# Expert phase of the trunk kernel: more groups of hidden activations computed ahead, with group 0 moved into the hand-over between gate construction and the value products

A Trainium2 kernel in raw Bass, reviewed for correctness before it was run.

## The reference

~~~python
import math
import jax
import jax.numpy as jnp
from jax import lax
import numpy as np
D_MODEL = 2048
BATCH = 1
SEQ = 512
DEPTH = 1
DEC_BATCH = 1
DEC_SEQ = 64
PAST_LEN = 128
CHUNK = 64
SC_WIDTH = 1024
SC_CONV_W = 3
DN_HEADS = 8
DN_DK = 128
DN_DV = 128
DN_CONV_W = 4
DN_QKV = DN_HEADS * (2 * DN_DK + DN_DV)
DN_VW = DN_HEADS * DN_DV
IN_SPLITS = (SC_WIDTH, SC_WIDTH, SC_WIDTH, DN_QKV, DN_VW, DN_HEADS, DN_HEADS, D_MODEL, D_MODEL)
IN_WIDTH = 3 * SC_WIDTH + DN_QKV + DN_VW + 2 * DN_HEADS + 2 * D_MODEL
PEER_HEADS = 8
PEER_NKEYS = 128
PEER_EXPERTS = PEER_NKEYS * PEER_NKEYS
PEER_QDIM = 256
PEER_HALF = PEER_QDIM // 2
PEER_TOPK = 16
PEER_BLOCK = 128
EPS = 1e-6
kernel_name = "hybrid_shortconv_gdn_peer_stream_step"
def rms_norm(x, g):
    xf = x.astype(jnp.float32)
    y = xf * lax.rsqrt(jnp.mean(xf * xf, axis=-1, keepdims=True) + EPS)
    return (y * g.astype(jnp.float32)).astype(x.dtype)
def l2_norm(x):
    return x * lax.rsqrt(jnp.sum(x * x, axis=-1, keepdims=True) + EPS)
def split_cols(a, sizes):
    out, start = [], 0
    for s in sizes:
        out.append(a[..., start:start + s])
        start += s
    return out
def causal_dwconv(x, w, buf):
    width, t = w.shape[0], x.shape[1]
    xp = jnp.concatenate([buf.astype(x.dtype), x], axis=1)
    y = xp[:, 0:t] * w[0]
    for i in range(1, width):
        y = y + xp[:, i:i + t] * w[i]
    return y, xp[:, t:]
def gated_delta_chunked(q, k, v, beta, g, s0, chunk):
    b, t, h, _ = q.shape
    dv = v.shape[-1]
    n = t // chunk
    def blocks(a):
        a = a.reshape((b, n, chunk, h) + a.shape[3:])
        return jnp.moveaxis(a, 3, 1)
    q, k, v, beta, g = (blocks(a) for a in (q, k, v, beta, g))
    gc = jnp.cumsum(g, axis=-1)
    causal = jnp.tril(jnp.ones((chunk, chunk), dtype=bool))
    eye = jnp.eye(chunk, dtype=q.dtype)
    decay = jnp.exp(jnp.where(causal, gc[..., :, None] - gc[..., None, :], -jnp.inf))
    kb = k * beta[..., None]
    lower = jnp.einsum('bhnid,bhnjd->bhnij', kb, k) * decay * (1.0 - eye)
    tmat = lax.linalg.triangular_solve(lower + eye, jnp.broadcast_to(eye, lower.shape),
                                       left_side=True, lower=True, unit_diagonal=True)
    u = jnp.einsum('bhnij,bhnje->bhnie', tmat, v * beta[..., None])
    w = jnp.einsum('bhnij,bhnjd->bhnid', tmat, kb * jnp.exp(gc)[..., None])
    qk = jnp.einsum('bhnid,bhnjd->bhnij', q, k) * decay
    qg = q * jnp.exp(gc)[..., None]
    g_last = gc[..., -1]
    kd = k * jnp.exp(g_last[..., None] - gc)[..., None]
    def step(s, xs):
        qk_i, qg_i, kd_i, u_i, w_i, gl_i = xs
        v_new = u_i - jnp.einsum('bhcd,bhde->bhce', w_i, s)
        o_i = jnp.einsum('bhcd,bhde->bhce', qg_i, s) + jnp.einsum('bhij,bhje->bhie', qk_i, v_new)
        s = s * jnp.exp(gl_i)[..., None, None] + jnp.einsum('bhcd,bhce->bhde', kd_i, v_new)
        return s, o_i
    xs = tuple(jnp.moveaxis(a, 2, 0) for a in (qk, qg, kd, u, w, g_last))
    s_fin, o = lax.scan(step, s0, xs)
    o = jnp.transpose(o, (1, 0, 3, 2, 4)).reshape(b, t, h, dv)
    return o, s_fin
def token_mixers(xn, dn_state, dn_buf, sc_buf, w_in, sc_conv_w, dn_conv_w, a_log, dt_bias,
                 dn_norm_g, w_br_sc, w_br_dn, w_o, chunk):
    b, t, _ = xn.shape
    proj = xn @ w_in
    sc_b, sc_c, sc_h, dn_qkv, dn_z, dn_beta, dn_a, gate_sc, gate_dn = split_cols(proj, IN_SPLITS)
    sc_conv, sc_buf_new = causal_dwconv(sc_c * sc_h, sc_conv_w, sc_buf)
    y_sc = (sc_b * sc_conv) @ w_br_sc
    qkv, dn_buf_new = causal_dwconv(dn_qkv, dn_conv_w, dn_buf)
    qkv = jax.nn.silu(qkv).astype(jnp.float32)
    q, k, v = split_cols(qkv, (DN_HEADS * DN_DK, DN_HEADS * DN_DK, DN_VW))
    q = l2_norm(q.reshape(b, t, DN_HEADS, DN_DK)) * (DN_DK ** -0.5)
    k = l2_norm(k.reshape(b, t, DN_HEADS, DN_DK))
    v = v.reshape(b, t, DN_HEADS, DN_DV)
    beta = jax.nn.sigmoid(dn_beta.astype(jnp.float32))
    g = -jnp.exp(a_log.astype(jnp.float32)) * jax.nn.softplus(dn_a.astype(jnp.float32) + dt_bias.astype(jnp.float32))
    o, s_new = gated_delta_chunked(q, k, v, beta, g, dn_state.astype(jnp.float32), chunk)
    z = dn_z.astype(jnp.float32).reshape(b, t, DN_HEADS, DN_DV)
    o = rms_norm(o, dn_norm_g) * jax.nn.silu(z)
    y_dn = o.reshape(b, t, DN_VW).astype(xn.dtype) @ w_br_dn
    merged = jax.nn.sigmoid(gate_sc) * y_sc + jax.nn.sigmoid(gate_dn) * y_dn
    return merged @ w_o, s_new.astype(dn_state.dtype), dn_buf_new, sc_buf_new
def peer(x, w_q, sub_keys, u_tab, v_tab):
    n = x.shape[0]
    q = (x @ w_q).reshape(n, PEER_HEADS, 2, PEER_HALF)
    s = jnp.einsum('nhpd,hpkd->nhpk', q, sub_keys).astype(jnp.float32)
    top_s, top_i = lax.top_k(s, PEER_TOPK)
    cand_s = (top_s[:, :, 0, :, None] + top_s[:, :, 1, None, :]).reshape(n, PEER_HEADS, PEER_TOPK * PEER_TOPK)
    cand_i = (top_i[:, :, 0, :, None] * PEER_NKEYS + top_i[:, :, 1, None, :]).reshape(n, PEER_HEADS, PEER_TOPK * PEER_TOPK)
    best_s, pos = lax.top_k(cand_s, PEER_TOPK)
    idx = jnp.take_along_axis(cand_i, pos, axis=-1)
    gate = jax.nn.softmax(best_s, axis=-1).astype(x.dtype)
    pad = (-n) % PEER_BLOCK
    nb = (n + pad) // PEER_BLOCK
    xp = jnp.pad(x, ((0, pad), (0, 0))).reshape(nb, PEER_BLOCK, x.shape[1])
    ip = jnp.pad(idx, ((0, pad), (0, 0), (0, 0))).reshape(nb, PEER_BLOCK, PEER_HEADS, PEER_TOPK)
    gp = jnp.pad(gate, ((0, pad), (0, 0), (0, 0))).reshape(nb, PEER_BLOCK, PEER_HEADS, PEER_TOPK)
    def block_fn(args):
        xb, ib, gb = args
        hid = jax.nn.gelu(jnp.einsum('td,thkd->thk', xb, u_tab[ib]), approximate=False)
        return jnp.einsum('thk,thkd->td', hid * gb, v_tab[ib])
    out = lax.map(block_fn, (xp, ip, gp))
    return out.reshape(nb * PEER_BLOCK, x.shape[1])[:n]
def trunk_layer(h, dn_state, dn_buf, sc_buf, norm1_g, w_in, sc_conv_w, dn_conv_w, a_log, dt_bias,
                dn_norm_g, w_br_sc, w_br_dn, w_o, norm2_g, peer_wq, peer_keys, peer_u, peer_v, chunk):
    mix, s_new, dn_buf_new, sc_buf_new = token_mixers(
        rms_norm(h, norm1_g), dn_state, dn_buf, sc_buf, w_in, sc_conv_w, dn_conv_w, a_log, dt_bias,
        dn_norm_g, w_br_sc, w_br_dn, w_o, chunk)
    h = h + mix
    b, t, d = h.shape
    h = h + peer(rms_norm(h, norm2_g).reshape(b * t, d), peer_wq, peer_keys, peer_u, peer_v).reshape(b, t, d)
    return h, s_new, dn_buf_new, sc_buf_new
def setup_inputs(seed: int = 0) -> dict:
    key = jax.random.key(seed)
    ks = jax.random.split(key, 24)
    f32 = jnp.float32
    L = DEPTH
    def nrm(k, shape, scale):
        return jax.random.normal(k, shape, f32) * scale
    dt = jnp.exp(jax.random.uniform(ks[10], (L, DN_HEADS), f32, math.log(1e-3), math.log(1e-1)))
    return {
        "x_prompt": nrm(ks[0], (BATCH, SEQ, D_MODEL), 1.0),
        "x_sample": nrm(ks[1], (DEC_BATCH, DEC_SEQ, D_MODEL), 1.0),
        "state_dn": nrm(ks[2], (L, DEC_BATCH, DN_HEADS, DN_DK, DN_DV), 0.1),
        "state_dn_conv": nrm(ks[3], (L, DEC_BATCH, DN_CONV_W - 1, DN_QKV), 1.0),
        "state_sc_conv": nrm(ks[4], (L, DEC_BATCH, SC_CONV_W - 1, SC_WIDTH), 1.0),
        "norm1_g": 1.0 + nrm(ks[5], (L, D_MODEL), 0.01),
        "w_in": nrm(ks[6], (L, D_MODEL, IN_WIDTH), D_MODEL ** -0.5),
        "sc_conv_w": nrm(ks[7], (L, SC_CONV_W, SC_WIDTH), SC_CONV_W ** -0.5),
        "dn_conv_w": nrm(ks[8], (L, DN_CONV_W, DN_QKV), DN_CONV_W ** -0.5),
        "dn_a_log": jnp.log(jax.random.uniform(ks[9], (L, DN_HEADS), f32, 1.0, 16.0)),
        "dn_dt_bias": dt + jnp.log(-jnp.expm1(-dt)),
        "dn_norm_g": 1.0 + nrm(ks[11], (L, DN_DV), 0.01),
        "w_br_sc": nrm(ks[12], (L, SC_WIDTH, D_MODEL), SC_WIDTH ** -0.5),
        "w_br_dn": nrm(ks[13], (L, DN_VW, D_MODEL), DN_VW ** -0.5),
        "w_o": nrm(ks[14], (L, D_MODEL, D_MODEL), D_MODEL ** -0.5),
        "norm2_g": 1.0 + nrm(ks[15], (L, D_MODEL), 0.01),
        "peer_wq": nrm(ks[16], (L, D_MODEL, PEER_HEADS * PEER_QDIM), D_MODEL ** -0.5),
        "peer_keys": nrm(ks[17], (L, PEER_HEADS, 2, PEER_NKEYS, PEER_HALF), PEER_HALF ** -0.5),
        "peer_u": nrm(ks[18], (L, PEER_EXPERTS, D_MODEL), D_MODEL ** -0.5),
        "peer_v": nrm(ks[19], (L, PEER_EXPERTS, D_MODEL), PEER_HEADS ** -0.5),
        "final_norm_g": 1.0 + nrm(ks[20], (D_MODEL,), 0.01),
    }
def reference(x_prompt, x_sample, state_dn, state_dn_conv, state_sc_conv, norm1_g, w_in, sc_conv_w,
              dn_conv_w, dn_a_log, dn_dt_bias, dn_norm_g, w_br_sc, w_br_dn, w_o, norm2_g, peer_wq,
              peer_keys, peer_u, peer_v, final_norm_g):
    hp, hs = x_prompt, x_sample
    dn_p, dnc_p, scc_p, dn_s, dnc_s, scc_s = [], [], [], [], [], []
    for l in range(DEPTH):
        weights = (norm1_g[l], w_in[l], sc_conv_w[l], dn_conv_w[l], dn_a_log[l], dn_dt_bias[l],
                   dn_norm_g[l], w_br_sc[l], w_br_dn[l], w_o[l], norm2_g[l], peer_wq[l], peer_keys[l],
                   peer_u[l], peer_v[l])
        zero_dn = jnp.zeros((BATCH, DN_HEADS, DN_DK, DN_DV), state_dn.dtype)
        zero_dnc = jnp.zeros((BATCH, DN_CONV_W - 1, DN_QKV), hp.dtype)
        zero_scc = jnp.zeros((BATCH, SC_CONV_W - 1, SC_WIDTH), hp.dtype)
        hp, s1, c1, c2 = trunk_layer(hp, zero_dn, zero_dnc, zero_scc, *weights, CHUNK)
        hs, s3, c3, c4 = trunk_layer(hs, state_dn[l], state_dn_conv[l], state_sc_conv[l], *weights, x_sample.shape[1])
        dn_p.append(s1); dnc_p.append(c1); scc_p.append(c2)
        dn_s.append(s3); dnc_s.append(c3); scc_s.append(c4)
    y_prompt = rms_norm(hp, final_norm_g)
    y_sample = rms_norm(hs, final_norm_g)
    return (y_prompt, y_sample, jnp.stack(dn_p), jnp.stack(dnc_p), jnp.stack(scc_p),
            jnp.stack(dn_s), jnp.stack(dnc_s), jnp.stack(scc_s))
_drawn_inputs = setup_inputs
def setup_inputs(seed=0):
    import zlib
    import numpy as np
    out = dict(_drawn_inputs(seed))
    spreads = {}
    factors = {'norm1_g': 8.677,
     'dn_norm_g': 200.0,
     'norm2_g': 196.8,
     'final_norm_g': 187.546,
     'state_sc_conv': 31.488,
     'state_dn_conv': 2.995}
    for name, (base, spread) in spreads.items():
        noise = np.random.default_rng([zlib.crc32(name.encode()), seed]).standard_normal(out[name].shape)
        drawn = base * np.exp(spread * noise) if base else spread * noise
        out[name] = jnp.asarray(drawn.astype(out[name].dtype))
    for name, factor in factors.items():
        out[name] = (out[name] * factor).astype(out[name].dtype)
    return out
~~~

## The kernel before

This version passed the check below.

Parts that the change does not touch are left out, as marked.

~~~python
import concourse.bass as bass
import numpy as np
from concourse import mybir
F32 = mybir.dt.float32
F32R = mybir.dt.float32r
U32 = mybir.dt.uint32
ALU = mybir.AluOpType
ACT = mybir.ActivationFunctionType
AX_X = mybir.AxisListType.X
D = 2048
TP, TS = 512, 64
T = TP + TS
HT = T // 2
KD = D // 128
C = 64
NCH = T // C
H = 8
HC = H * C
SCW, SC_TAPS = 1024, 3
QKV, DN_TAPS = 3072, 4
NSC, NQKV, NZ = SCW // 128, QKV // 128, 1024 // 128
DK = 128
NK = 128
TOPK = 16
HK = H * TOPK
G2 = 4
NG = NK // G2
TB = 48
NTB = T // TB
EPS = 1e-6
NEG = -1e30
LEVELS = 6
NPIECE = 8
FILL = 12
EARLY = 4
PLAIN = 4
BLOCKS = (0, 128, 256, 384, T - 128)
NBL = len(BLOCKS)
P_A = 0
N_A = NQKV + 1
P_B = P_A + 2 * N_A
P_C = P_B + 6 * NSC
P_Z = P_C + 3 * KD
P_D = P_Z + 2 * NZ
P_D2 = P_D + 2 * KD
P_E = P_D2 + KD
P_F = P_E + 2 * KD
P_G = P_F + 2 * KD
N_PIECES = P_G + 2 * 2 * G2 * NG
CONST = {}
_at = 0
# ... lines 52 to 55 left out
N_CONST = _at
VEC = {}
# ... lines 58 to 63 left out
N_VEC = _at
def trunk_program(nc, x_in, w_in, vec_in, const_in, s0_in, keys_in, y_out, sp_out, ss_out, dnc_out, scc_out,
                  qkv_d, z_d, o_d, half_d, sig_d, gates_d, hid_d):
    base = -(-nc.sbuf_base // 64) * 64
    CH = T * 4
# ... lines 69 to 111 left out
    AW = T + 2 * (DN_TAPS - 1)
# ... lines 113 to 120 left out
    SW = T + 2 * (SC_TAPS - 1)
# ... lines 122 to 184 left out
    GB = NK * TB * 4
# ... lines 186 to 196 left out
    ps = [nc.alloc_psum_tensor(f"ps{i}", [128, 2, 512], F32) for i in range(2)]
    aux = nc.alloc_psum_tensor("aux", [128, 4, 512], F32)
    raw_flat = aux[0:64, 2:4, :].rearrange("p a b -> p (a b)")[:, 0:T]
    raw_tok = raw_flat.rearrange("p (n c) -> p n c", c=C)
    names = """raw_full0 raw_full1 hi_done lo_done piece_used group_done evacuated0 evacuated1
# ... lines 202 to 211 left out
        pickT_done onehots gmat_ps gmat_out gates_kept0 gates_kept1
        gt_in0 gt_in1 hid_kept0 hid_kept1 gl_in0 gl_in1 m_done m_hi m_lo tails_kept y_kept0 y_kept1 dve_waited act_waited pe_waited""".split()
    S = {n: nc.alloc_semaphore(n) for n in names}
    def halves(t):
        return t.rearrange("p (a b) -> p a b", a=2)
    def both(slot):
        return ps[slot][:, :, 0:HT]
    def heads(t, n=C):
# ... lines 220 to 233 left out
        body(0)
        with eng.Fori(1, n) as i:
            body(i)
    EV_B = (N_A // 2 + 1, N_A // 2)
    EV_C = (EV_B[0] + 2 * NSC, EV_B[1] + NSC)
    EV_Z = (EV_C[0] + KD, EV_C[1] + KD)
    EV_D = (EV_Z[0] + NZ // 2, EV_Z[1] + NZ // 2)
    EV_D2 = (EV_D[0] + KD // 2, EV_D[1] + KD // 2)
    EV_E = (EV_D2[0] + KD // 2, EV_D2[1] + KD // 2)
    EV_F = (EV_E[0] + KD // 2, EV_E[1] + KD // 2)
    EV_G = (EV_F[0] + KD // 2, EV_F[1] + KD // 2)
    PER_G = (G2 + KD) // 2
    EV_END = (EV_G[0] + NG * PER_G, EV_G[1] + NG * PER_G)
    HPA, HPB, HPC, HPZ, HPD, HPD2, HPE, HPF, HPG = (
        p // 2 for p in (P_A, P_B, P_C, P_Z, P_D, P_D2, P_E, P_F, P_G))
    HPV = HPG + EARLY * G2
    HPS = HPV + (EARLY - 1) * 4
    EV_V = (EV_G[0] + EARLY * G2 // 2, EV_G[1] + EARLY * G2 // 2)
    EV_S = tuple(e + (EARLY - 1) * KD // 2 for e in EV_V)
    UNITS = TB // 4
    NP1 = NCH - 1
    AFTER = (0, 2, 3, 5, 6)
    block_context = nc.Block()
    block = block_context.__enter__()
    @block.sync
    def _(sp):
        def load(hp, slot):
            if not (isinstance(hp, int) and hp == 0):
                sp.wait_ge(S["lo_done"], 2 * hp + slot - 1)
            sp.dma_start(wr[slot][:, :, :].rearrange("p a n -> p (a n)"), w_in[2 * hp + slot, :, :]
                         ).then_inc(S[f"raw_full{slot}"], 16)
        def loads(hp, n, c0=0):
            for c in range(c0, c0 + n):
                load(hp + 2 + c // 2, c % 2)
# ... lines 268 to 278 left out
        def qk_stores(i):
            loads(HPA + 2 * i, 2)
            if not isinstance(i, int):
                qk_store(2 * i - 1, 1)
            loads(HPA + 2 * i + 1, 2)
            qk_store(2 * i, 0)
        peel(sp, H, qk_stores)
        qk_store(2 * H - 1, 1)
        with sp.Fori(0, H // 2) as i:
            for u in range(2):
                loads(HPA + 16 + 2 * i + u, 2)
                sp.wait_ge(S["silu_done"], 17 + 2 * i + u)
                sp.dma_start(qkv_d[:, :, 16 + 2 * i + u, :].rearrange("n p c -> p n c"),
                             sv[u][:, :].rearrange("p (n c) -> p n c", c=C)).then_inc(S[f"kept_sv{u}"], 16)
        loads(HPA + 24, 2)
        sp.dma_start(dnc_out, tail[:, :, :, :]).then_inc(S["tails_kept"], 16)
        for u in range(2):
# ... lines 296 to 302 left out
        def run(n, kind, i):
# ... lines 304 to 309 left out
            def z_store(m):
                u = m % 2
                sp.wait_ge(S[f"evacuated{u}"], EV_Z[u] + m // 2 + 1)
                sp.dma_start(z_d[m, :, :], csg[u][:, :]).then_inc(S[f"kept_z{u}"], 16)
            for k in range(FILL):
# ... lines 315 to 355 left out
        def gates_and_heads(i):
            for m in range(4):
                u = m % 2
                loads(HPD + 4 * i + m, 2)
                sp.wait_ge(S[f"evacuated{u}"], EV_D[u] + 2 * i + m // 2 + 1)
                sp.dma_start(sig_d[4 * i + m, :, :], sgd[u][:, :]).then_inc(S[f"sig_kept{u}"], 16)
        head_load(0)
# ... lines 363 to 369 left out
        def half_again(i):
            for u in range(2):
                loads(HPD2 + i, 1, u)
                if not isinstance(i, int):
                    sp.wait_ge(S["merged"], 2 * i + u - 1)
# ... lines 375 to 377 left out
        def x_again(i):
            for u in range(2):
                loads(HPE + 2 * i + u, 2)
                if not isinstance(i, int):
                    sp.wait_ge(S[f"evacuated{u}"], EV_E[u] + i)
                sp.dma_start(xr[u][:, :], x_in[:, 2 * i + u, :]).then_inc(S[f"xr_in{u}"], 16)
        peel(sp, KD // 2, x_again)
        sp.dma_start(keys[:, :, :], keys_in).then_inc(S["keys_in"], 16)
        with sp.Fori(0, KD // 2) as i:
            loads(HPF + 2 * i, 4)
        for k in range(PLAIN):
            loads(HPG + k, 2)
            sp.wait_ge(S[f"evacuated{k % 2}"], EV_G[k % 2] + k // 2 + 1)
            sp.dma_start(hid_d[k, :, :], gl[k % 2][:, :]).then_inc(S[f"hid_kept{k % 2}"], 16)
        with sp.Fori(0, NTB // 2) as i:
            for u in range(2):
                loads(HPG + PLAIN + 2 * i + u, 2)
                sp.wait_ge(S["gmat_out"], UNITS * (2 * i + u + 1))
                sp.dma_start(gates_d[:, :, 2 * i + u, :].rearrange("g p n -> p g n"),
                             gbuf[u][:, :, :].rearrange("p (g i) t -> p g (i t)", i=G2)
                             ).then_inc(S[f"gates_kept{u}"], 16)
                sp.wait_ge(S[f"evacuated{u}"], EV_G[u] + PLAIN // 2 + i + 1)
                sp.dma_start(hid_d[PLAIN + 2 * i + u, :, :], gl[u][:, :]).then_inc(S[f"hid_kept{u}"], 16)
        for u in range(2):
            sp.wait_ge(S[f"gates_kept{u}"], 16 * NTB // 2)
            sp.wait_ge(S[f"hid_kept{u}"], 16 * EARLY * G2 // 2)
        def gate_load(g, u):
            if not (isinstance(g, int) and g < 2):
                sp.wait_ge(S["m_done"], G2 * (g - 1))
            sp.dma_start(gtile[u][:, :, :, :].rearrange("p a i t -> p a (i t)"), gates_d[g, :, :, :]
                         ).then_inc(S[f"gt_in{u}"], 16)
        def hidden_load(g):
            for k in range(G2):
                if G2 * g + k >= 2:
                    sp.wait_ge(S["m_done"], G2 * g + k - 1)
                sp.dma_start(gl[k % 2][:, :], hid_d[G2 * g + k, :, :]).then_inc(S[f"gl_in{k % 2}"], 16)
        gate_load(0, 0)
        gate_load(1, 1)
        hidden_load(0)
        hidden_load(1)
        for g in range(EARLY - 1):
            gate_load(g + 2, g % 2)
            loads(HPV + 4 * g, 8)
            if g + 2 < EARLY:
                hidden_load(g + 2)
        def step(g, hp, par):
            loads(hp, 2 * G2)
            gate_load(g + 2, par)
            loads(hp + G2, 2 * G2)
        with sp.Fori(0, (NG - EARLY) // 2 - 1) as i:
            for u in range(2):
                step(EARLY - 1 + 2 * i + u, HPS + 8 * (2 * i + u), 1 - u)
        step(NG - 3, HPS + 8 * (NG - 2 - EARLY), 1)
        loads(HPS + 8 * (NG - 1 - EARLY), 16)
        loads(HPS + 8 * (NG - EARLY), 4)
        def y_store(i):
            for u in range(2):
# ... lines 435 to 450 left out
    def _(act):
        def hi(hp, slot):
            act.wait_ge(S[f"raw_full{slot}"], 16 * hp + 16)
            if not (isinstance(hp, int) and hp == 0):
                act.wait_ge(S["piece_used"], 2 * hp + slot - 1)
            act.activation(wh[slot][:, :, :], wr[slot][:, :, :], ACT.Copy).then_inc(S["hi_done"], 1)
        def his(hp, n, c0=0):
            for c in range(c0, c0 + n):
                hi(hp + 1 + c // 2, c % 2)
# ... lines 460 to 463 left out
        def norm(c):
            act.wait_ge(S["norm_ms"], c + 1)
            act.activation(rst[:, :], ms[:, :], ACT.Sqrt).then_inc(S["norm_root"], 1)
            if c < 2:
                for k in range(KD):
                    act.wait_ge(S["norm_scaled"], KD * c + k + 1)
                    act.activation(xh[:, k, :], nt[k % 2][:, :], ACT.Copy).then_inc(S["norm_hi"], 1)
        for u in range(2):
            hi(0, u)
# ... lines 473 to 478 left out
        def qkv_in(m, i, u, piece, ev, first):
            his(piece, 2)
            act.wait_ge(S["piece_used"], 2 * piece + 2)
            if first:
                act.wait_ge(S["pads_set"], 2)
# ... lines 484 to 491 left out
            act.activation(tail[:, m, :, :], ps[u][:, 1, HT - 2 * TS:HT].rearrange(
                "p (a b) -> p a b", a=2)[:, :, TS - w:TS], ACT.Copy).then_inc(S[f"evacuated{u}"], 1)
        def silu_out(m, u, out):
            act.wait_ge(S["conv_done"], m + 1)
# ... lines 496 to 527 left out
        his(HPA + 24, 2)
        act.wait_ge(S["piece_used"], P_B)
        act.activation(halves(bar[:, :]), both(0), ACT.Copy).then_inc(S["evacuated0"], 1)
        for u in range(2):
            act.wait_ge(S[f"kept_sv{u}"], 16 * H // 2)
# ... lines 533 to 546 left out
        def fill(k, kind, i):
            hp = fill_base(kind, i)
            his(hp, 1, k)
            if kind == "B":
                j = 2 * i + k // 6
                if k % 6 == 1:
                    act.wait_ge(S["evacuated1"], EV_B[1] + j)
                    act.wait_ge(S["piece_used"], 2 * hp + k + 1)
                    act.activation(halves(ctmp[:, :]), both(0), ACT.Copy).then_inc(S["evacuated0"], 1)
                if k in (6, 11):
                    j = 2 * i + k // 7
                    act.wait_ge(S["evacuated0"], EV_B[0] + 2 * j + 2)
                    act.activation(yh[:, j, :], yt[:, :], ACT.Copy).then_inc(S["sc_hi"], 1)
            if kind == "C" and k % 3 == 1:
                m = 4 * i + k // 3
                act.wait_ge(S["evacuated1"], EV_C[1] + m - 1)
                act.wait_ge(S["piece_used"], 2 * hp + k + 1)
                act.activation(halves(csg[k // 3 % 2][:, :]), both(0), ACT.Sigmoid).then_inc(S["evacuated0"], 1)
            if kind == "Z" and k % 2 == 1:
                z_out(k // 2, 2 * hp + k + 1)
        def z_out(m, used):
            u = m % 2
            act.wait_ge(S["evacuated1"], EV_Z[1])
            if m >= 2:
                act.wait_ge(S[f"kept_z{u}"], 16 * (m // 2))
            act.wait_ge(S["piece_used"], used)
            act.activation(halves(csg[u][:, :]), both(u), ACT.Silu).then_inc(S[f"evacuated{u}"], 1)
        def delta(n, kind, i):
            act.wait_ge(S["masked"], 2 * n + 1)
# ... lines 576 to 580 left out
            act.wait_ge(S["xt_ps"], n + 1)
            act.activation(yy[:, :], aux[0:64, 3, :], ACT.Copy).then_inc(S["y1_done"], 1)
            fill(1, kind, i)
            fills = {1: (2, 3), 2: (4,), 3: (5, 6), 4: (7,), 5: (8,)}
            for l in range(1, LEVELS):
                act.wait_ge(S["p_ps"], 5 * n + l)
                act.activation(pp[:, :], aux[0:64, 2, :], ACT.Copy).then_inc(S["p_copied"], 1)
                for k in fills[l]:
                    fill(k, kind, i)
            fill(9, kind, i)
            act.wait_ge(S["vn_ps"], n + 1)
            act.activation(vb[:, :, :], pair(2), ACT.Copy).then_inc(S["vn_done"], 1)
            fill(10, kind, i)
            if not (isinstance(n, int) and n == 0):
                act.wait_ge(S["o_kept"], 16 * n)
            act.wait_ge(S["o_ps"], n + 1)
            act.activation(oo[:, :], aux[:, 0, :], ACT.Copy).then_inc(S["o_copied"], 1)
            fill(11, kind, i)
        chunks(act, delta)
# ... lines 600 to 602 left out
        def gate_dn(i, m):
            u = m % 2
            his(HPD + 4 * i + m, 2)
            if not (isinstance(i, int) and m < 2):
                act.wait_ge(S[f"sig_kept{u}"], 16 * (2 * i + m // 2))
            act.wait_ge(S["piece_used"], P_D + 8 * i + 2 * m + 2)
            act.activation(halves(sgd[u][:, :]), both(u), ACT.Sigmoid).then_inc(S[f"evacuated{u}"], 1)
        act.wait_ge(S["o_kept"], 16 * NCH)
        act.wait_ge(S["sc_lo"], NSC)
        act.wait_ge(S["s_done"], NCH)
        for u in range(2):
            act.wait_ge(S[f"kept_z{u}"], 16 * NZ // 2)
            act.wait_ge(S[f"half_kept{u}"], 16 * KD // 2)
        act.wait_ge(S["piece_used"], P_Z)
        def gated(i):
            for u in range(2):
# ... lines 619 to 629 left out
            for u in range(2):
                act.wait_ge(S["go_scaled"], 2 * i + u + 1)
                act.activation(yh[:, 2 * i + u, :], gt_[u][:, :], ACT.Copy).then_inc(S["go_hi"], 1)
            gate_dn(i, 3)
        peel(act, H // 2, gated)
        def merged_hi(m):
            act.wait_ge(S["merged"], m + 1)
            act.activation(xh[:, m, :], mg[:, m, :], ACT.Copy).then_inc(S["mg_hi"], 1)
        act.wait_ge(S["piece_used"], P_D2)
        def d2(i):
            his(HPD2 + i, 1)
            if not isinstance(i, int):
                merged_hi(2 * i - 1)
            his(HPD2 + i, 1, 1)
            merged_hi(2 * i)
        peel(act, KD // 2, d2)
        merged_hi(KD - 1)
        def e(i):
            his(HPE + 2 * i, 2)
            if not isinstance(i, int):
                act.wait_ge(S["evacuated1"], EV_E[1] + i)
                square(1, 2 * i - 1, 1)
            his(HPE + 2 * i + 1, 2)
            act.wait_ge(S["evacuated0"], EV_E[0] + i + 1)
            square(1, 2 * i, 0)
        peel(act, KD // 2, e)
        act.wait_ge(S["evacuated1"], EV_F[1])
        square(1, KD - 1, 1)
        act.wait_ge(S["piece_used"], P_F)
        norm(1)
        def queries(h):
            for u in range(2):
                his(HPF + 2 * h + u, 2)
                if not isinstance(h, int):
                    act.wait_ge(S["score_ps"], h)
                act.wait_ge(S["piece_used"], P_F + 4 * h + 2 * u + 2)
                act.activation(halves(qh[u][:, :]), both(u), ACT.Copy).then_inc(S[f"evacuated{u}"], 1)
        peel(act, H, queries)
        def plain(k):
            his(HPG + k, 2)
            if k >= 2:
                act.wait_ge(S[f"hid_kept{k % 2}"], 16 * (k // 2))
            act.wait_ge(S["piece_used"], P_G + 2 * k + 2)
            act.activation(halves(gl[k % 2][:, :]), both(k % 2), ACT.Gelu).then_inc(S[f"evacuated{k % 2}"], 1)
        for k in range(PLAIN - 1):
            plain(k)
        act.wait_ge(S["shifted"], H)
        act.activation(gate[:, :, :, :], gate[:, :, :, :], ACT.Exp).then_inc(S["gate_exp"], 1)
        plain(PLAIN - 1)
        act.wait_ge(S["pickT_ps"], 1)
        flat = aux[:, :, :].rearrange("p a b -> p (a b)")
        for x in range(3):
            c = 128 * NBL * x
            act.activation(idxT[x][:, 0:TP], flat[:, c:c + TP], ACT.Copy)
            done = act.activation(idxT[x][:, TP:T], flat[:, c + 128 * NBL - TS:c + 128 * NBL], ACT.Copy)
        done.then_inc(S["pickT_done"], 1)
        def gmats(i):
            for b in range(2):
                if not isinstance(i, int):
                    act.wait_ge(S[f"gates_kept{b}"], 16 * i)
                for r_ in range(UNITS):
                    un = UNITS * b + r_
                    act.wait_ge(S["gmat_ps"], 2 * UNITS * i + un + 1)
                    act.activation(gbuf[b][:, :, 4 * r_:4 * r_ + 4],
                                   aux[:, un % 2, :].rearrange("p (t i) -> p i t", t=4),
                                   ACT.Copy).then_inc(S["gmat_out"], 1)
                    hp = HPG + PLAIN + 2 * i + b
                    if r_ == UNITS // 2 - 1:
                        his(hp, 1)
                    if r_ == UNITS - 1:
                        his(hp, 1, 1)
                        act.wait_ge(S[f"hid_kept{b}"], 16 * i + 16 * PLAIN // 2)
                        act.wait_ge(S["piece_used"], 2 * hp + 2)
                        act.activation(halves(gl[b][:, :]), both(b), ACT.Gelu).then_inc(S[f"evacuated{b}"], 1)
        peel(act, NTB // 2, gmats)
        for u in range(2):
            act.wait_ge(S[f"gates_kept{u}"], 16 * NTB // 2)
        def hidden(hp, g, par, last=False):
            for k in range(G2):
                q = k % 2
                his(hp + k, 2)
                act.wait_ge(S["piece_used"], 2 * (hp + k) + 2)
                act.wait_ge(S["m_done"], G2 * g + k - 1)
                act.activation(halves(gl[q][:, :]), both(q), ACT.Gelu).then_inc(S[f"evacuated{q}"], 1)
                act.wait_ge(S["m_done"], G2 * g + k + 1)
                act.activation(yh[:, G2 * par + k, :], mm[q][:, :], ACT.Copy).then_inc(S["m_hi"], 1)
        def early(g):
            if g >= 2:
                act.wait_ge(S["piece_used"], 2 * (HPV + 4 * (g - 1)))
            for k in range(G2):
                act.wait_ge(S["m_done"], G2 * g + k + 1)
                act.activation(yh[:, G2 * (g % 2) + k, :], mm[k % 2][:, :], ACT.Copy).then_inc(S["m_hi"], 1)
        early(0)
        early(1)
        for g in range(EARLY - 1):
            his(HPV + 4 * g, 8)
            if g + 2 < EARLY:
                early(g + 2)
        with act.Fori(0, (NG - EARLY) // 2 - 1) as i:
            for u in range(2):
                hp = HPS + 8 * (2 * i + u)
                hidden(hp, EARLY + 2 * i + u, u)
                his(hp + G2, 8)
        for g in range(NG - 3, NG - 1):
            hp = HPS + 8 * (g + 1 - EARLY)
            hidden(hp, g + 1, (g + 1) % 2)
            his(hp + G2, 8)
        for k in range(KD):
            if k % 2 == 0 and k // 2 < KD // 2 - 2:
                his(HPS + 8 * (NG - EARLY), 1, k // 2)
            act.wait_ge(S[f"evacuated{k % 2}"], EV_END[k % 2] - KD // 2 + k // 2 + 1)
            square(2, k, k % 2)
        norm(2)
    @block.vector
    def _(dve):
# ... lines 745 to 754 left out
        def norm(c):
            wait("norm_sum", KD * (c + 1))
            dve.tensor_scalar(halves(ms[:, :]), aux[:, 0:2, 0:HT], 1.0 / D, EPS, ALU.mult, ALU.add
                              ).then_inc(S["norm_ms"], 1)
            wait("norm_root", c + 1)
# ... lines 760 to 762 left out
            for k in range(0, KD, 2):
                for u in range(2):
                    if k:
                        if c < 2:
                            wait("norm_lo", KD * c + k + u - 1)
                        else:
                            wait(f"y_kept{u}", 16 * k // 2)
                    dve.scalar_tensor_tensor(nt[u][:, :], mg[:, k + u, :], vector(("g1", "g2", "gf")[c], k + u),
# ... lines 771 to 781 left out
        def conv(m, i, u):
            wait(f"evacuated{u}", i + 1)
            if u < 2 and not (isinstance(m, int) and m < 2):
                wait("silu_done", m - 1)
# ... lines 786 to 790 left out
            for k in range(1, DN_TAPS):
                wait("conv_step", w * m + k)
                dve.scalar_tensor_tensor(cv[u][:, 0:n], cbuf[u][:, k:k + n],
                                         vec[:, bass.ds(a + DN_TAPS * m + k, 1)], cv[u][:, 0:n],
                                         ALU.mult, ALU.add
                                         ).then_inc(S["conv_step"] if k < w else S["conv_done"], 1)
        def l2_sum(m, u, scale):
            wait("l2_sum", m + 1)
# ... lines 799 to 817 left out
        Q_SCALE = float(DK)
# ... lines 819 to 951 left out
        def fill(k, kind, i):
# ... lines 953 to 964 left out
            if kind == "C" and k % 3 == 2:
# ... lines 966 to 972 left out
                else:
                    wait(f"half_kept{s}", 32 * i)
                wait("piece_used", 2 * hp + k + 1)
                dve.tensor_tensor(halves(cm[s % 2][:, :]), halves(csg[s % 2][:, :]), both(1), ALU.mult
                                  ).then_inc(S["evacuated1"], 1)
        def short_conv(j, used):
# ... lines 979 to 982 left out
            wait("evacuated0", EV_B[0] + 2 * j + 1)
            wait("piece_used", used)
            dve.tensor_copy(scb[:, w + TP:2 * w + TP], vec[:, bass.ds(a + w * j, w)])
            dve.tensor_tensor(scb[:, w:w + HT], ctmp[:, 0:HT], ps[1][:, 0, 0:HT], ALU.mult)
# ... lines 987 to 999 left out
        def short_out(j, used):
            w = SC_TAPS - 1
            if not (isinstance(j, int) and j == 0):
                wait("sc_lo", j)
            wait("piece_used", used)
            dve.tensor_tensor(yt[:, 0:HT], scv[:, 0:HT], ps[0][:, 0, 0:HT], ALU.mult)
            dve.tensor_tensor(yt[:, HT:TP], scv[:, HT:TP], ps[0][:, 1, 0:TP - HT], ALU.mult)
# ... lines 1007 to 1040 left out
        def d2(i):
            for u in range(2):
                m = 2 * i + u
                wait(f"hb_in{u}", 32 * i + 32)
                wait("piece_used", P_D2 + m + 1)
                dve.tensor_tensor(halves(dt[u][:, :]), halves(sgr[u][:, :]), both(u), ALU.mult
                                  ).then_inc(S[f"evacuated{u}"], 1)
                wait(f"evacuated{u}", EV_D2[u] + i + 1)
                dve.tensor_tensor(mg[:, m, :], hb[u][:, :], dt[u][:, :], ALU.add).then_inc(S["merged"], 1)
                if not (isinstance(m, int) and m == 0):
# ... lines 1051 to 1054 left out
        with dve.Fori(0, KD // 2) as i:
            for u in range(2):
                wait(f"xr_in{u}", 16 * i + 16)
                wait("piece_used", P_E + 4 * i + 2 * u + 2)
                dve.tensor_tensor(halves(mg[:, 2 * i + u, :]), halves(xr[u][:, :]), both(u), ALU.add
                                  ).then_inc(S[f"evacuated{u}"], 1)
        for u in range(2):
            wait(f"evacuated{u}", EV_F[u])
        norm(1)
        wait("norm_lo", 2 * KD)
        NEGMAX = -3.0e38
        STEPS = 11
# ... lines 1067 to 1159 left out
        for u in range(2):
            wait(f"gates_kept{u}", 16 * NTB // 2)
        def gate_hidden(g, par, k):
            q = k % 2
            if not (isinstance(g, int) and g == 0 and k < 2):
                wait("m_lo", G2 * g + k - 1)
            dve.tensor_tensor(mm[q][:, :].rearrange("p (a t) -> p a t", t=TB),
                              gl[q][:, :].rearrange("p (a t) -> p a t", t=TB),
                              gtile[par][:, :, k, :], ALU.mult).then_inc(S["m_done"], 1)
            wait("m_hi", G2 * g + k + 1)
            dve.tensor_tensor(yl[:, G2 * par + k, :], mm[q][:, :], yh[:, G2 * par + k, :].bitcast(F32),
                              ALU.subtract).then_inc(S["m_lo"], 1)
        def early(g):
            wait(f"gt_in{g % 2}", 16 * (g // 2 + 1))
            for k in range(G2):
                wait(f"gl_in{k % 2}", 16 * ((G2 * g + k) // 2 + 1))
                gate_hidden(g, g % 2, k)
        def hidden(g, gi, par):
            wait(f"gt_in{par}", 16 * (EARLY // 2) + 16 * gi + 16)
            for k in range(G2):
                wait(f"evacuated{k % 2}", EV_S[k % 2] + PER_G * (g - EARLY) + k // 2 + 1)
                gate_hidden(g, par, k)
        def collect(hp, g):
            for d in range(KD // 2):
                wait("group_done", (KD // 2) * g + d + 1)
                dve.tensor_tensor(halves(mg[:, 2 * d, :]), halves(mg[:, 2 * d, :]), both(0), ALU.add
                                  ).then_inc(S["evacuated0"], 1)
                wait("piece_used", 2 * hp + d + 1)
                dve.tensor_tensor(halves(mg[:, 2 * d + 1, :]), halves(mg[:, 2 * d + 1, :]), both(1), ALU.add
                                  ).then_inc(S["evacuated1"], 1)
        early(0)
        early(1)
        for g in range(EARLY - 1):
            collect(HPV + 4 * g, g)
            if g + 2 < EARLY:
                early(g + 2)
        with dve.Fori(0, (NG - EARLY) // 2 - 1) as i:
            for u in range(2):
                hidden(EARLY + 2 * i + u, i, u)
                collect(HPS + 8 * (2 * i + u) + G2, EARLY - 1 + 2 * i + u)
        for g in range(NG - 3, NG - 1):
            hidden(g + 1, (NG - EARLY) // 2 - 1, (g + 1) % 2)
            collect(HPS + 8 * (g + 1 - EARLY) + G2, g)
        collect(HPS + 8 * (NG - EARLY), NG - 1)
        for u in range(2):
            wait(f"evacuated{u}", EV_END[u])
        norm(2)
    @block.tensor
    def _(pe):
        def piece(hp, c, slot, high, low, k0, first, last, tiles_=range(NPIECE), done=("piece_used",),
                  between=lambda t: None, ready=None):
            w = c % 2
# ... lines 1212 to 1224 left out
        def product(hp, c0, slot, ev, high, low, n, ready=None):
            if not (isinstance(ev, int) and ev == 0):
                pe.wait_ge(S[f"evacuated{slot}"], ev)
            for c in range(n):
                pe.wait_ge(S["lo_done"], 2 * hp + c0 + c + 1)
# ... lines 1230 to 1281 left out
        def fill(k, kind, i):
# ... lines 1283 to 1297 left out
            if part == 0:
                pe.wait_ge(S[f"evacuated{slot}"], ev)
            if kind == "C" and k == 2:
                pe.wait_ge(S["sc_lo"], NSC)
# ... lines 1302 to 1410 left out
        def queries(h):
# ... lines 1412 to 1414 left out
            for u in range(2):
                pe.wait_ge(S[f"evacuated{u}"], EV_F[u] + h + 1)
            if not isinstance(h, int):
                pe.wait_ge(S["scores_read"], h)
# ... lines 1419 to 1435 left out
        def gmats(i):
            for b in range(2):
                hp = HPG + PLAIN + 2 * i + b
                def unit(r_):
                    un = UNITS * b + r_
# ... lines 1441 to 1447 left out
                    last.then_inc(S["gmat_ps"], 1)
                pe.wait_ge(S[f"evacuated{b}"], EV_G[b] + PLAIN // 2 + i)
                for c in range(2):
                    pe.wait_ge(S["lo_done"], 2 * hp + c + 1)
                    piece(hp, c, b, xh, xl, NPIECE * c, c == 0, c == 1,
                          between=lambda t: unit(6 * c + AFTER.index(t)) if t in AFTER else None)
                    unit(6 * c + 5)
        for k in range(PLAIN):
            product(HPG + k, 0, k % 2, EV_G[k % 2] + k // 2, xh, xl, 2)
        turn()
        pe.wait_ge(S["pickT_done"], 1)
        peel(pe, NTB // 2, gmats)
        def hidden(hp, ev0, ev1):
            for k in range(G2):
                product(hp + k, 0, k % 2, (ev0, ev1)[k % 2] + k // 2, xh, xl, 2)
        def values(hp, g, par, ev, after=lambda d: None):
            pe.wait_ge(S["m_lo"], G2 * g + G2)
            for d in range(KD // 2):
                pe.wait_ge(S["lo_done"], 2 * hp + d + 1)
                for x in range(2):
                    pe.wait_ge(S[f"evacuated{x}"], ev[x] + d)
                    piece(hp, d, x, yh, yl, G2 * par, True, True, range(G2 * x, G2 * x + G2),
                          ("group_done", "piece_used")[x:])
                after(d)
        for g in range(EARLY - 1):
            values(HPV + 4 * g, g, g % 2, [e + g * KD // 2 for e in EV_V])
        def step(g, hp, par):
            base = [e + PER_G * (g - EARLY + 1) for e in EV_S]
            hidden(hp, base[0], base[1])
            values(hp + G2, g, par, [e + G2 // 2 for e in base])
        with pe.Fori(0, (NG - EARLY) // 2) as i:
            for u in range(2):
                step(EARLY - 1 + 2 * i + u, HPS + 8 * (2 * i + u), 1 - u)
        def last_sums(d):
            for k in (2 * d - 2, 2 * d - 1):
                if k >= 0:
                    norm_sum(2, k, k % 2, k == 0, k == KD - 1)
        values(HPS + 8 * (NG - EARLY), NG - 1, 1, [e - KD // 2 for e in EV_END], last_sums)
        last_sums(KD // 2)
    block_context.__exit__(None, None, None)
# ... lines 1488 to 1507 left out
def kernel(x_prompt, x_sample, state_dn, state_dn_conv, state_sc_conv, norm1_g, w_in, sc_conv_w, dn_conv_w,
# ... lines 1509 to 1522 left out
    sc_b, sc_c, sc_h, qkv_w, z_w, beta_w, a_w, gsc_w, gdn_w = (w[:, a:b] for a, b in zip(edges, edges[1:]))
    ba = np.zeros((D, 128), np.float32)
    ba[:, 0:H] = beta_w
    ba[:, 32:32 + H] = a_w
    stream = [pieces(qkv_w), pieces(ba)]
    stream.append(np.stack([pieces(m).reshape(NSC, 2, 128, 1024) for m in (sc_c, sc_h, sc_b)], axis=1
                           ).reshape(-1, 128, 1024))
    stream.append(np.concatenate([pieces(gsc_w).reshape(KD, 2, 128, 1024),
                                  pieces(f["w_br_sc"][0]).reshape(KD, 1, 128, 1024)], axis=1
                                 ).reshape(-1, 128, 1024))
    stream += [pieces(z_w), pieces(gdn_w), pieces(f["w_br_dn"][0])]
    stream += [pieces(f["w_o"][0]), pieces(f["peer_wq"][0])]
    u = f["peer_u"][0].reshape(NK, NG, G2, 2, NPIECE, 128).transpose(1, 2, 3, 5, 4, 0).reshape(NG, 2 * G2, 128, 1024)
    v = f["peer_v"][0].reshape(NK, NG, G2, KD // 2, 2, 128).transpose(1, 3, 0, 4, 2, 5).reshape(
        NG, KD // 2, 128, 1024)
    stream += [u[g] for g in range(EARLY)] + [v[g] for g in range(EARLY - 1)]
    for g in range(EARLY - 1, NG - 1):
        stream += [u[g + 1], v[g]]
    stream.append(v[NG - 1])
    stream = np.concatenate(stream, axis=0)
    assert stream.shape == (N_PIECES, 128, 1024)
    vec = np.zeros((128, N_VEC), np.float32)
    def put(name, value):
        a, n = VEC[name]
        vec[:, a:a + n] = value
    def columns(a, n):
        return a.reshape(a.shape[0], n, 128).transpose(2, 1, 0).reshape(128, -1)
    put("g1", columns(f["norm1_g"], KD))
    put("g2", columns(f["norm2_g"], KD))
    put("gf", columns(f["final_norm_g"][None], KD))
    put("dnw", columns(f["dn_conv_w"][0], NQKV))
    put("scw", columns(f["sc_conv_w"][0], NSC))
    put("dng", f["dn_norm_g"][0][:, None])
    put("alog", np.broadcast_to(f["dn_a_log"][0], (128, H)))
    put("dtb", np.broadcast_to(f["dn_dt_bias"][0], (128, H)))
    put("dnst", columns(f["state_dn_conv"][0, 0], NQKV))
    put("scst", columns(f["state_sc_conv"][0, 0], NSC))
    arrays = {
        "x": x, "w": stream, "vec": vec, "const": constants(),
        "s0": np.ascontiguousarray(f["state_dn"][0, 0].transpose(1, 0, 2)),
        "keys": np.ascontiguousarray(f["peer_keys"][0].reshape(KD, NK, 128).transpose(2, 0, 1)),
    }
    outs = {"y": (128, KD, T), "sp": (128, H, 128), "ss": (128, H, 128),
            "dnc": (128, NQKV, 2, DN_TAPS - 1), "scc": (128, NSC, 2, SC_TAPS - 1)}
    scratch = {"qkv_s": (NCH, 128, NQKV, C), "z_s": (NZ, 128, T), "o_s": (NCH, 128, HC),
               "half_s": (KD, 128, T), "sig_s": (KD, 128, T),
               "gates_s": (NG, 128, NTB, G2 * TB), "hid_s": (EARLY * G2, 128, T)}
    nc = bacc.Bacc("TRN2", target_bir_lowering=False, num_devices=1)
    args = [nc.dram_tensor(f"in_{n}", a.shape, F32, kind="ExternalInput").ap() for n, a in arrays.items()]
    args += [nc.dram_tensor(f"out_{n}", s, F32, kind="ExternalOutput").ap() for n, s in outs.items()]
    args += [nc.dram_tensor(n, s, F32, kind="Internal").ap() for n, s in scratch.items()]
    trunk_program(nc, *args)
    r = run_bass_kernel_spmd(nc, [{f"in_{n}": a for n, a in arrays.items()}], core_ids=[0]).results[0]
    y = r["out_y"].transpose(2, 1, 0).reshape(T, D)
    dn = [r[f"out_{n}"].transpose(1, 0, 2)[None, None] for n in ("sp", "ss")]
    dnc = r["out_dnc"].transpose(2, 3, 1, 0).reshape(2, DN_TAPS - 1, QKV)
    scc = r["out_scc"].transpose(2, 3, 1, 0).reshape(2, SC_TAPS - 1, SCW)
    out = (y[None, 0:TP], y[None, TP:], dn[0], dnc[None, None, 0], scc[None, None, 0],
           dn[1], dnc[None, None, 1], scc[None, None, 1])
    return tuple(np.ascontiguousarray(a) for a in out)
~~~

## The change

The change gives the tensor engine more work while the vector engine selects top experts. The number of early groups rises from 4 to 6, and the plain hidden products issued before the gate matrices rise from 4 to 8. Groups 1 to 5 are computed ahead and parked in DRAM. Group 0 is computed last and gated directly from `gl`, so its products cover the wait for the stored gates and the first gate loads. The weight stream, hidden-store indices and semaphore targets are shifted to match.

~~~diff
--- before.py
+++ after.py
@@ -31,10 +31,11 @@
 NEG = -1e30
 LEVELS = 6
 NPIECE = 8
 FILL = 12
-EARLY = 4
-PLAIN = 4
+EARLY = 6
+KEPT = (EARLY - 1) * G2
+PLAIN = KEPT - NTB
 BLOCKS = (0, 128, 256, 384, T - 128)
 NBL = len(BLOCKS)
 P_A = 0
 N_A = NQKV + 1
@@ -245,10 +246,12 @@
     PER_G = (G2 + KD) // 2
     EV_END = (EV_G[0] + NG * PER_G, EV_G[1] + NG * PER_G)
     HPA, HPB, HPC, HPZ, HPD, HPD2, HPE, HPF, HPG = (
         p // 2 for p in (P_A, P_B, P_C, P_Z, P_D, P_D2, P_E, P_F, P_G))
-    HPV = HPG + EARLY * G2
+    HPU = HPG + KEPT
+    HPV = HPU + G2
     HPS = HPV + (EARLY - 1) * 4
+    EV_U = (EV_G[0] + KEPT // 2, EV_G[1] + KEPT // 2)
     EV_V = (EV_G[0] + EARLY * G2 // 2, EV_G[1] + EARLY * G2 // 2)
     EV_S = tuple(e + (EARLY - 1) * KD // 2 for e in EV_V)
     UNITS = TB // 4
     NP1 = NCH - 1
@@ -397,24 +400,25 @@
                              gbuf[u][:, :, :].rearrange("p (g i) t -> p g (i t)", i=G2)
                              ).then_inc(S[f"gates_kept{u}"], 16)
                 sp.wait_ge(S[f"evacuated{u}"], EV_G[u] + PLAIN // 2 + i + 1)
                 sp.dma_start(hid_d[PLAIN + 2 * i + u, :, :], gl[u][:, :]).then_inc(S[f"hid_kept{u}"], 16)
+        loads(HPU, 2)
         for u in range(2):
             sp.wait_ge(S[f"gates_kept{u}"], 16 * NTB // 2)
-            sp.wait_ge(S[f"hid_kept{u}"], 16 * EARLY * G2 // 2)
+            sp.wait_ge(S[f"hid_kept{u}"], 16 * KEPT // 2)
         def gate_load(g, u):
             if not (isinstance(g, int) and g < 2):
                 sp.wait_ge(S["m_done"], G2 * (g - 1))
             sp.dma_start(gtile[u][:, :, :, :].rearrange("p a i t -> p a (i t)"), gates_d[g, :, :, :]
                          ).then_inc(S[f"gt_in{u}"], 16)
         def hidden_load(g):
             for k in range(G2):
-                if G2 * g + k >= 2:
-                    sp.wait_ge(S["m_done"], G2 * g + k - 1)
-                sp.dma_start(gl[k % 2][:, :], hid_d[G2 * g + k, :, :]).then_inc(S[f"gl_in{k % 2}"], 16)
+                sp.wait_ge(S["m_done"], G2 * g + k - 1)
+                sp.dma_start(gl[k % 2][:, :], hid_d[G2 * (g - 1) + k, :, :]).then_inc(S[f"gl_in{k % 2}"], 16)
         gate_load(0, 0)
+        loads(HPU + 1, 2)
         gate_load(1, 1)
-        hidden_load(0)
+        loads(HPU + 2, 4)
         hidden_load(1)
         for g in range(EARLY - 1):
             gate_load(g + 2, g % 2)
             loads(HPV + 4 * g, 8)
@@ -670,13 +674,14 @@
             if k >= 2:
                 act.wait_ge(S[f"hid_kept{k % 2}"], 16 * (k // 2))
             act.wait_ge(S["piece_used"], P_G + 2 * k + 2)
             act.activation(halves(gl[k % 2][:, :]), both(k % 2), ACT.Gelu).then_inc(S[f"evacuated{k % 2}"], 1)
-        for k in range(PLAIN - 1):
+        for k in range(PLAIN - 2):
             plain(k)
         act.wait_ge(S["shifted"], H)
         act.activation(gate[:, :, :, :], gate[:, :, :, :], ACT.Exp).then_inc(S["gate_exp"], 1)
-        plain(PLAIN - 1)
+        for k in range(PLAIN - 2, PLAIN):
+            plain(k)
         act.wait_ge(S["pickT_ps"], 1)
         flat = aux[:, :, :].rearrange("p a b -> p (a b)")
         for x in range(3):
             c = 128 * NBL * x
@@ -701,10 +706,8 @@
                         act.wait_ge(S[f"hid_kept{b}"], 16 * i + 16 * PLAIN // 2)
                         act.wait_ge(S["piece_used"], 2 * hp + 2)
                         act.activation(halves(gl[b][:, :]), both(b), ACT.Gelu).then_inc(S[f"evacuated{b}"], 1)
         peel(act, NTB // 2, gmats)
-        for u in range(2):
-            act.wait_ge(S[f"gates_kept{u}"], 16 * NTB // 2)
         def hidden(hp, g, par, last=False):
             for k in range(G2):
                 q = k % 2
                 his(hp + k, 2)
@@ -718,9 +721,22 @@
                 act.wait_ge(S["piece_used"], 2 * (HPV + 4 * (g - 1)))
             for k in range(G2):
                 act.wait_ge(S["m_done"], G2 * g + k + 1)
                 act.activation(yh[:, G2 * (g % 2) + k, :], mm[k % 2][:, :], ACT.Copy).then_inc(S["m_hi"], 1)
-        early(0)
+        for k in range(G2):
+            his(HPU + k, 2)
+            if k < 2:
+                act.wait_ge(S[f"hid_kept{k}"], 16 * KEPT // 2)
+            else:
+                act.wait_ge(S["m_done"], k - 1)
+            act.wait_ge(S["piece_used"], 2 * (HPU + k) + 2)
+            act.activation(halves(gl[k % 2][:, :]), both(k % 2), ACT.Gelu).then_inc(S[f"evacuated{k % 2}"], 1)
+            if k == 1:
+                for u in range(2):
+                    act.wait_ge(S[f"gates_kept{u}"], 16 * NTB // 2)
+            for j in {1: (0, 1), 2: (2,), 3: (3,)}.get(k, ()):
+                act.wait_ge(S["m_done"], j + 1)
+                act.activation(yh[:, j, :], mm[j % 2][:, :], ACT.Copy).then_inc(S["m_hi"], 1)
         early(1)
         for g in range(EARLY - 1):
             his(HPV + 4 * g, 8)
             if g + 2 < EARLY:
@@ -1171,9 +1187,9 @@
                               ALU.subtract).then_inc(S["m_lo"], 1)
         def early(g):
             wait(f"gt_in{g % 2}", 16 * (g // 2 + 1))
             for k in range(G2):
-                wait(f"gl_in{k % 2}", 16 * ((G2 * g + k) // 2 + 1))
+                wait(f"gl_in{k % 2}", 16 * ((G2 * (g - 1) + k) // 2 + 1))
                 gate_hidden(g, g % 2, k)
         def hidden(g, gi, par):
             wait(f"gt_in{par}", 16 * (EARLY // 2) + 16 * gi + 16)
             for k in range(G2):
@@ -1186,9 +1202,12 @@
                                   ).then_inc(S["evacuated0"], 1)
                 wait("piece_used", 2 * hp + d + 1)
                 dve.tensor_tensor(halves(mg[:, 2 * d + 1, :]), halves(mg[:, 2 * d + 1, :]), both(1), ALU.add
                                   ).then_inc(S["evacuated1"], 1)
-        early(0)
+        wait("gt_in0", 16)
+        for k in range(G2):
+            wait(f"evacuated{k % 2}", EV_U[k % 2] + k // 2 + 1)
+            gate_hidden(0, 0, k)
         early(1)
         for g in range(EARLY - 1):
             collect(HPV + 4 * g, g)
             if g + 2 < EARLY:
@@ -1468,8 +1487,9 @@
                     pe.wait_ge(S[f"evacuated{x}"], ev[x] + d)
                     piece(hp, d, x, yh, yl, G2 * par, True, True, range(G2 * x, G2 * x + G2),
                           ("group_done", "piece_used")[x:])
                 after(d)
+        hidden(HPU, EV_U[0], EV_U[1])
         for g in range(EARLY - 1):
             values(HPV + 4 * g, g, g % 2, [e + g * KD // 2 for e in EV_V])
         def step(g, hp, par):
             base = [e + PER_G * (g - EARLY + 1) for e in EV_S]
@@ -1534,9 +1554,9 @@
     stream += [pieces(f["w_o"][0]), pieces(f["peer_wq"][0])]
     u = f["peer_u"][0].reshape(NK, NG, G2, 2, NPIECE, 128).transpose(1, 2, 3, 5, 4, 0).reshape(NG, 2 * G2, 128, 1024)
     v = f["peer_v"][0].reshape(NK, NG, G2, KD // 2, 2, 128).transpose(1, 3, 0, 4, 2, 5).reshape(
         NG, KD // 2, 128, 1024)
-    stream += [u[g] for g in range(EARLY)] + [v[g] for g in range(EARLY - 1)]
+    stream += [u[g] for g in range(1, EARLY)] + [u[0]] + [v[g] for g in range(EARLY - 1)]
     for g in range(EARLY - 1, NG - 1):
         stream += [u[g + 1], v[g]]
     stream.append(v[NG - 1])
     stream = np.concatenate(stream, axis=0)
@@ -1565,9 +1585,9 @@
     outs = {"y": (128, KD, T), "sp": (128, H, 128), "ss": (128, H, 128),
             "dnc": (128, NQKV, 2, DN_TAPS - 1), "scc": (128, NSC, 2, SC_TAPS - 1)}
     scratch = {"qkv_s": (NCH, 128, NQKV, C), "z_s": (NZ, 128, T), "o_s": (NCH, 128, HC),
                "half_s": (KD, 128, T), "sig_s": (KD, 128, T),
-               "gates_s": (NG, 128, NTB, G2 * TB), "hid_s": (EARLY * G2, 128, T)}
+               "gates_s": (NG, 128, NTB, G2 * TB), "hid_s": (KEPT, 128, T)}
     nc = bacc.Bacc("TRN2", target_bir_lowering=False, num_devices=1)
     args = [nc.dram_tensor(f"in_{n}", a.shape, F32, kind="ExternalInput").ap() for n, a in arrays.items()]
     args += [nc.dram_tensor(f"out_{n}", s, F32, kind="ExternalOutput").ap() for n, s in outs.items()]
     args += [nc.dram_tensor(n, s, F32, kind="Internal").ap() for n, s in scratch.items()]
~~~

## The check

The check is the build for the chip, then a run in the instruction-level simulator with its race detector on. The run must end, and the outputs must be finite and agree with the reference within bounds. The ways it can end:

A. it passes
B. a data race: two accesses to the same memory (SBUF, PSUM or DRAM) that nothing orders, a PSUM bank conflict among them
C. a semaphore race: a wait that different increments can meet, or an increment or clear that is not ordered with a wait and can change what the wait sees
D. deadlock or hang: instructions wait on each other for ever, whether the build finds the cycle, the simulator stops, or the run times out
E. NaN or inf turns up in an output or on the way
F. wrong values: finite, but they differ from the reference by more than the check allows
G. a read of memory that was never written or still holds another tile's data, or an access out of bounds
H. the build refuses the kernel: no space, an operand or instruction that the hardware rules do not allow, or a check of the builder such as low-precision accumulation
I. the chip stops the program with an error

## The review, before the run

The riskiest part is the new hand-over, where five queues interleave.

**Stream and piece counts.** `KEPT` = 20 and `PLAIN` = 8, and 8 + NTB 12 = 20. The stream now holds u[1..5] (40 pieces), u[0] (8), v[0..4] (40), then alternating u and v. That matches `HPU = HPG + KEPT`, `HPV = HPU + 4` and `HPS = HPV + 20`. From `HPG`, 44 + 26·8 + 4 = 256 half-pairs, which equals `2*G2*NG`. SP covers the new block with `loads(HPU, 2)`, `loads(HPU + 1, 2)` and `loads(HPU + 2, 4)`. ACT covers it with four `his(HPU + k, 2)`. There is no gap or repeat.

**Evacuation counts.** Each slot gets 4 plain and 6 gate-phase increments, so `EV_U = EV_G + 10`. Group 0 adds 2, giving `EV_V = EV_G + 12`. PE waits `EV_U + k//2` and DVE waits `EV_U + k//2 + 1`. `EV_END` does not depend on EARLY. DVE's first `collect` increment follows PE's wait on `m_lo` 4, so ACT and DVE increments cannot mix.

**Hand-over, traced for deadlock.**
- `loads(HPU, 2)` needs lo of HPU+1. That needs ACT's `his(HPU, 2)` and PE's product HPU, neither of which needs a gate load.
- SP then passes the kept waits and issues `gate_load(0, 0)`. `loads(HPU + 1, 2)` needs lo of HPU+2, reached by ACT's k=1 `his`.
- ACT at k=1 waits `m_done` 1 and 2. DVE needs only `gt_in0` 16 and the two evacuations, all already issued.
- At k=2, ACT's hi of HPU+3 needs raw data from `loads(HPU + 1, 2)`, already issued.
- `loads(HPU + 2, 4)` needs lo of HPU+3 and then HPV. ACT reaches these at k=2 and k=3 without needing `hidden_load(1)`. No cycle remains.

**`gl` reuse.** For k<2 ACT waits `hid_kept{k}` ≥ 160, which is ten stores. For k=2 and 3 it waits `m_done` 1 and 2, the previous reads of the same slot. `hidden_load(1)` waits `m_done` 3, 4, 5, 6, so it overwrites each slot only after its last read. Removing the `>= 2` guard is correct.

**`gl_in` and DRAM indices.** Groups 1 to 5 make ten loads per slot. `16 * ((G2*(g-1)+k)//2 + 1)` ends at 160. `hid_d[G2*(g-1)+k]` matches stream order, and the largest index, 19, fits `KEPT`. SP waits all stores before reading `hid_d` or `gates_d`.

**`yh`, `yl`, `mm`, `gtile` against gate buffers.** ACT's `gates_kept` wait moved but still precedes its first `yh` write. DVE keeps its own wait before `mm` and `yl`. `gate_load` still follows SP's. Before that wait ACT newly touches only `wr`, `wh`, `gl` and `ps`, all already live alongside `gbuf` during gate construction.

**`gtile`.** `gate_load(g)` for g ≥ 2 waits `m_done` 4(g-1). `hidden` expects `16*3 + 16*gi + 16`, which is 64 for group 6, after loads 0, 2, 4, 6.

**Plain phase.** `hid_kept` 16·(k//2) serialises stores up to k=7, and gate construction starts from 64. Exp now comes after six plains. `shifted` comes from DVE, with no visible dependence on plains 6 and 7, and `turn()` still follows all eight products.

**Longer early loop.** SP, ACT, PE and DVE agree on collect(g) then early(g+2) for g up to 3. ACT's `piece_used` 2·(HPV+4(g-1)) frees each `yh` half. EARLY stays even, so parities `1 - u` hold.

**Numerics.** Each group has the same products, and value sums keep order 0 to 31.

The place deserving least trust is the omitted address map and DVE selection code, which could assume the shorter plain phase. However, plain work already used these buffers in the same window.

A 90%, B 3%, C 1%, D 3%, E 0.5%, F 1.5%, G 0.5%, H 0.4%, I 0.1%

Forecast: A.

## The result

The version passed the check.

## Which parts matter

Each of these was run through the same check:

- the change without its part at lines 401 to 416 (from `for u in range(2):`) of the kernel before: was refused by the build ("IndexError: index 20 for dimension 0 is out of range [0, 20) for [20, 128, 576]. Note bass does not support negative indexing. /   line 1593, in kernel: trunk_program(nc, *args) /   line 261, in trunk_program: @block.sync")
- the change without its part at lines 705 to 722 (from `for u in range(2):`) of the kernel before: deadlocked ("DeadlockException: Deadlock detected! / simulate(): machine quiescent with 49 timeline(s) still parked — deadlock: /   core 0 I-1304: parked on SemWait { wait: SyncWait { sync_type: semaphore, id: 103, ant_name: Some("lo_done"), wait_mode: sem_ge_imm, wait_value: Some(317), wait_reg: None }, receive_overhead_ns: 0 }")
- the change without its part at lines 1175 to 1190 (from `wait(f"gl_in{k % 2}", 16 * ((G2 * g + k) // 2 + 1))`) of the kernel before: deadlocked ("DeadlockException: Deadlock detected! / simulate(): machine quiescent with 47 timeline(s) still parked — deadlock: /   core 0 I-1318: parked on SemWait { wait: SyncWait { sync_type: semaphore, id: 103, ant_name: Some("lo_done"), wait_mode: sem_ge_imm, wait_value: Some(321), wait_reg: None }, receive_overhead_ns: 0 }")

## Why

The version passed. Three runs, each with one part left out, show that those three parts are needed; the rest below rests on counting. With `P_G` = 274, `HPG` is 137, `HPU` 157, `HPV` 161 and `HPS` 181.

**Scratch indices.** Group 0 is no longer stored, so `hid_d` holds `KEPT` = 20 tiles. `hidden_load(g)` reads `hid_d[G2 * (g - 1) + k, :, :]`, and its largest index is 4·4 + 3 = 19. With the SP part left out, the old `G2 * g + k` reaches 20 at g = 5, and the build refused it: "index 20 for dimension 0 is out of range [0, 20)". That build error came first. By count, the old `hid_kept` target of 16·12 against ten stores per slot would also have hung (not run).

**Weight pipeline.** In SP order, `loads(HPU, 2)` stands before `gate_load(0, 0)`. Its first load, half-pair 159 slot 0, waits for `lo_done` 2·159 − 1 = 317. That needs the hi copy of half-pair 158, made by the new ACT line `his(HPU + k, 2)` at k = 0.

With the ACT part left out, the hi copies stop at half-pair 157, so `lo_done` can reach only 316. SP stops at `loads(HPU, 2)` and never issues `gate_load(0, 0)`. DVE waits for `gt_in0`, and ACT in `early(0)` waits for `m_done` 1. The run deadlocked on wait value 317. PE's first `lo_done` wait in the product of `HPU + 1` asks for the same value, so the message alone does not name the queue.

**Where group 0 comes from.** DVE now waits for `EV_U[k % 2] + k // 2 + 1`, the Gelu results, and not for a hidden load. In SP order, `loads(HPU + 2, 4)` stands before `hidden_load(1)`, now the first hidden load.

With the DVE part left out, `early(0)` waits for `gl_in0` 16, which only `hidden_load(1)` can give. SP is held earlier, at `loads(HPU + 2, 4)`, whose first wait is 2·161 − 1 = 321. That needs ACT's `his(HPU + 2, 2)`. ACT is held before that line, at k = 1, on `m_done` 1, which DVE never gives. A queue parked on exactly 321, a value that PE's product of `HPU + 3` also asks for. Had SP gone on, `hidden_load(1)` itself waits for `m_done` 3.

**ACT and DVE in step.** After its first multiply, DVE waits for `m_hi` 1 before the second. ACT's `1: (0, 1)` copies tile 0 before waiting for `m_done` 2, so both proceed. Waiting for both values before the first copy would close a cycle (not run). The Gelu for k = 1 precedes these waits, so DVE's second input is ready.

**Buffers.** ACT overwrites `gl` at k = 0 and 1 only after `hid_kept` reaches 160, all ten stores of that slot. At k = 2 and 3 it waits for `m_done` 1 and 2. `hidden_load(1)` then waits for `m_done` 3 to 6, the last read of each slot. ACT still waits for `gates_kept` before its first `yh` write.

**Counts.** Slot evacuations are 4 plain, 6 in the gate phase and 2 for group 0, which matches `EV_U` and `EV_V`. Group 6 finds `gt_in0` at 64. The half-pairs sum to 44 + 26·8 + 4 = 256, the length of the phase.

**Not settled.** No run isolates the stream reorder, the move of Exp or the moved `gates_kept` wait. Leaving u[0] first in the stream should pair gates with other groups' activations and give wrong values (not run). The memory map, the `lo_done` increments and most of the selection code are left out, and no timing is shown.

## On a chip

Nothing shown ran on a chip. The Trainium skill's page "DMA: Bandwidth & Descriptors" warns that two DMAs in flight on one semaphore can satisfy a wait before the earlier data has landed; by the code, `gl_in`, `gt_in`, `hid_kept` and `gates_kept` each have only one DMA in flight per slot here. Speed, and the chip's Gelu and reduced-precision matmul results against the bounds, rest on nothing shown.

## The review in hindsight

The forecast was right. The deciding step was the hand-over trace: "That needs ACT's `his(HPU, 2)` and PE's product HPU, neither of which needs a gate load." It walked SP's interleaved loads against ACT's hi copies half-pair by half-pair. Two of the runs with a part left out deadlocked at waits in that stretch, 317 and 321, and the third broke the `hid_d` index the review bounded at 19.

One step was incomplete. "DVE needs only `gt_in0` 16 and the two evacuations" leaves out `wait("m_hi", G2 * g + k + 1)`, which stands in `gate_hidden` between the first and second multiply. So `m_done` 2 depends on ACT's own copy of tile 0. The conclusion holds because ACT takes the pair `(0, 1)` in order, copying tile 0 before it waits for the second value. That should have been said, since it is the tightest back-and-forth between ACT and DVE in the new block.

## What to carry to other kernels

When work moves between queues that also share a prefetch pipeline, place every prefetch step in code order against the new waits and compute the semaphore value each one needs; a queue that skips its share, or is held before it, stops the others, as the 317 and 321 deadlocks show. When the first item of a series stops going through a buffer, shift its index and count wherever it is stored, loaded and awaited: one side left unshifted gave an out-of-range index, another a wait for a load that could not be issued. With DMAs, also check that each slot has its own semaphore and that each semaphore has at most one transfer in flight, or that the wait takes the total of those in flight.
